# A change to a kernel

A Trainium2 kernel in raw Bass for eight cores. Each change is traced through the code before it is run; then its result is given, and at the end why.

## The inputs

From the reference program:

~~~python
D_MODEL = 1024
BATCH = 8
SEQ = 2048
DEPTH = 2
PLE_DIM = 256
HEAD_DIM = 64
N_HEADS_A = 8
N_HEADS_B = 8
N_KV_B = 2
DILATED_PATTERNS = ((128, 1), (512, 4), (2048, 16))
WINDOW_B = 128
NUM_BUCKETS = 32
MAX_DISTANCE = 1024
D_FF = ((8 * D_MODEL + 3 * 256 - 1) // (3 * 256)) * 256
RMS_EPS = 1e-6
NEG_INF = -1e30
WIDTH_A = N_HEADS_A * HEAD_DIM
WIDTH_BQ = N_HEADS_B * HEAD_DIM
WIDTH_BKV = N_KV_B * HEAD_DIM
IN_SPLITS = (WIDTH_A, WIDTH_A, WIDTH_A, WIDTH_BQ, WIDTH_BKV, WIDTH_BKV, D_MODEL, D_MODEL)
D_IN = sum(IN_SPLITS)
kernel_name = "hybrid_dilated_window_gqa_encoder"
def setup_inputs(seed: int = 0) -> dict:
    key = jax.random.key(seed)
    ks = jax.random.split(key, 24)
    f32 = jnp.float32
    def nrm(k_, shape, scale):
        return jax.random.normal(k_, shape, f32) * scale
    def gain(k_, shape):
        return 1.0 + 0.05 * jax.random.normal(k_, shape, f32)
    return {
        "x": nrm(ks[0], (BATCH, SEQ, D_MODEL), 1.0),
        "p": nrm(ks[1], (DEPTH, BATCH, SEQ, PLE_DIM), 1.0),
        "rel_table": nrm(ks[2], (NUM_BUCKETS, N_HEADS_A + N_HEADS_B), 0.1),
        "norm_mix_g": gain(ks[3], (DEPTH, D_MODEL)),
        "w_in": nrm(ks[4], (DEPTH, D_MODEL, D_IN), D_MODEL ** -0.5),
        "qnorm_a_g": gain(ks[5], (DEPTH, HEAD_DIM)),
        "knorm_a_g": gain(ks[6], (DEPTH, HEAD_DIM)),
        "qnorm_b_g": gain(ks[7], (DEPTH, HEAD_DIM)),
        "knorm_b_g": gain(ks[8], (DEPTH, HEAD_DIM)),
        "sink_b": nrm(ks[9], (DEPTH, N_HEADS_B), 0.5),
        "w_branch_a": nrm(ks[10], (DEPTH, WIDTH_A, D_MODEL), WIDTH_A ** -0.5),
        "w_branch_b": nrm(ks[11], (DEPTH, WIDTH_BQ, D_MODEL), WIDTH_BQ ** -0.5),
        "w_out": nrm(ks[12], (DEPTH, D_MODEL, D_MODEL), D_MODEL ** -0.5),
        "norm_ffn_g": gain(ks[13], (DEPTH, D_MODEL)),
        "w_ffn_gate": nrm(ks[14], (DEPTH, D_MODEL, D_FF), D_MODEL ** -0.5),
        "w_ffn_up": nrm(ks[15], (DEPTH, D_MODEL, D_FF), D_MODEL ** -0.5),
        "w_ffn_down": nrm(ks[16], (DEPTH, D_FF, D_MODEL), D_FF ** -0.5),
        "norm_ple_g": gain(ks[17], (DEPTH, D_MODEL)),
        "w_ple_gate": nrm(ks[18], (DEPTH, D_MODEL, D_MODEL), D_MODEL ** -0.5),
        "w_ple_proj": nrm(ks[19], (DEPTH, PLE_DIM, D_MODEL), PLE_DIM ** -0.5),
    }
~~~

## The kernel

This version passes the check below. Parts that the changes do not touch are left out, as marked.

~~~python
import numpy as np
import collections
from contextlib import ExitStack
import concourse.bass as bass
import concourse.mybir as mybir
from concourse.bass_utils import run_bass_kernel_spmd
F32 = mybir.dt.float32
BF16 = mybir.dt.bfloat16
AF = mybir.ActivationFunctionType
ALU = mybir.AluOpType
T = 2048
D = 1024
NCH = 8
TC = 512
NTC = 4
DFF = 2816
EPS = 1e-6
NEG = -30000.0
# ... lines 19 to 24 stand in the diff
        self.call = None
    def __getattr__(self, name):
        def f(*a, **k):
            self.call = (name, a, k)
            return self
# ... lines 30 to 35 left out
class Sched:
    ENG = ("pe", "act", "dve", "pool", "sp")
# ... lines 38 to 46 left out
    def _sem(self, key):
        if key not in self.sems:
            name = "s_" + "_".join(str(k) for k in (key if isinstance(key, tuple) else (key,)))
            self.sems[key] = self.stack.enter_context(self.nc.semaphore(name))
            self.count[key] = 0
        return self.sems[key]
# ... lines 53 to 65 left out
    def _waits(self, eng, toks, rawkeys):
# ... lines 67 to 70 left out
        for k, v in need.items():
            if k == eng and (eng == "pe" or k not in rawkeys):
                continue
            if self.waited[eng].get(k, 0) >= v:
                continue
            self.waited[eng][k] = v
            s = self._sem(k)
            self.prog[eng].append(lambda e, s=s, v=v: e.wait_ge(s, v))
# ... lines 79 to 85 left out
    def op(self, eng, fn, reads=(), writes=(), inc=True):
        toks = self._deps(reads, writes)
        raw = set()
        for r in reads:
            st = self.res.get(r)
            if st and st[0]:
                raw.add(st[0][0])
        self._waits(eng, toks, raw)
        s = self._sem(eng)
        call = _capture(fn)
        if inc:
            self.count[eng] += 1
            tok = (eng, self.count[eng])
            self.prog[eng].append(lambda e, c=call, s=s: getattr(e, c[0])(*c[1], **c[2]).then_inc(s, 1))
        else:
            tok = (eng, self.count[eng] + 1)
            self.prog[eng].append(lambda e, c=call: getattr(e, c[0])(*c[1], **c[2]))
        self._record(tok, reads, writes)
    def dma(self, eng, fn, chan, reads=(), writes=()):
        toks = [t for t in self._deps(reads, writes) if t[0] != chan]
        self._waits(eng, toks, set(k for k, _ in toks))
        s = self._sem(chan)
        self.count[chan] += 16
        tok = (chan, self.count[chan])
        call = _capture(fn)
        self.prog[eng].append(lambda e, c=call, s=s: getattr(e, c[0])(*c[1], **c[2]).then_inc(s, 16))
        self._record(tok, reads, writes)
# ... lines 113 to 131 left out
    def wait_all(self, eng, keys):
# ... lines 133 to 139 left out
        self._waits(eng, toks, set(k for k, _ in toks))
# ... lines 141 to 150 left out
def _emat():
    E = np.zeros((33, len(STRIPS), 512), np.float32)
    for si, (d, half, c0, width) in enumerate(STRIPS):
# ... lines 154 to 156 left out
        E[code, si, m] = 1.0
# ... lines 158 to 167 left out
def build(n_layers=2):
    nc = bass.Bass("TRN2", target_bir_lowering=False, dynamic_dma_scratch_size=4096)
    def din(name, shape):
        return nc.dram_tensor(name, list(shape), F32, kind="ExternalInput").ap()
    x_d = din("x", [D, T])
    p_d = din("p", [2, 256, T])
    w_in_d = din("w_in", [2, D, 4352])
    w_a_d = din("w_branch_a", [2, 512, D])
    w_b_d = din("w_branch_b", [2, 512, D])
    w_out_d = din("w_out", [2, D, D])
    w_g_d = din("w_ffn_gate", [2, D, DFF])
    w_u_d = din("w_ffn_up", [2, D, DFF])
    w_d_d = din("w_ffn_down", [2, DFF, D])
    w_pg_d = din("w_ple_gate", [2, D, D])
    w_pp_d = din("w_ple_proj", [2, 256, D])
    vecs_d = din("vecs", [128, 2 * NVL])
    tab_d = din("rel_table", [32, 16])
# ... lines 185 to 192 stand in the diff
    with ExitStack() as stack:
        def sb(name, shape, dt):
            return stack.enter_context(nc.sbuf_tensor(name, list(shape), dt))
        X = sb("X", [128, NTC, NCH, TC], F32)
        hT = sb("hT", [128, NCH, T], BF16)
        ring = [sb(f"ring{i}", [128, 4096], BF16) for i in range(3)]
        Ebuf = sb("Ebuf", [128, 8, EW], BF16)
        G = sb("G", [128, 22784], BF16)
        YP = sb("YP", [128, 11264], BF16)
# ... lines 202 to 210 left out
        psb = [stack.enter_context(nc.psum_tensor(f"ps{i}", [128, 512], F32)) for i in range(8)]
        S = Sched(nc, stack)
# ... lines 213 to 215 left out
        def ap(base, off, dims):
            return bass.AP(base.tensor, base.offset + off, [base.ap[0]] + [list(d) for d in dims])
        def Gv(off_bytes, nbytes, dt):
            a = G[:, off_bytes // 2:(off_bytes + nbytes) // 2]
            return a if dt == BF16 else a.bitcast(dt)
# ... lines 221 to 225 left out
        def hc(c, n):
            return hT[:, c, n * TC:(n + 1) * TC]
        qpad = [[Xb(0, (2 * b + u) * 4096, 4096, BF16) for u in range(2)] for b in range(2)]
        kbuf = [Xb(1, b * 5120, 5120, BF16) for b in range(2)]
        vst = [Xb(1, 10240 + i * 1024, 1024, BF16) for i in range(4)]
        acc = [Xb(2, u * 8192, 8192, F32) for u in range(2)]
        ob = [Xb(2, i * 2048, 2048, F32) for i in range(8)]
        qbT = Xb(3, 0, 16384, BF16).rearrange("p (c t) -> p c t", c=4)
        vt = Gv(0, 27136, BF16).rearrange("p (t f) -> p t f", f=256)
        kb = [Gv(27136 + u * 4096, 4096, BF16) for u in range(2)]
        vb = Gv(35328, 6144, BF16).rearrange("p (t f) -> p t f", f=192)
        Dn = [Gv(41472 + i * 2048, 2048, F32) for i in range(2)]
        mg = Gv(0, 16384, BF16).rearrange("p (c t) -> p c t", c=8)
        vx = Gv(16384, 8192, BF16).rearrange("p (k n) -> p k n", k=8)
# ... lines 240 to 246 stand in the diff
        P = [YP[:, 8192 + i * 512:8192 + (i + 1) * 512] for i in range(6)]
        WD = YP[:, 0:11264].rearrange("p (k n) -> p k n", k=11)
        R_X = lambda n: [("x", c, n) for c in range(NCH)]
# ... lines 250 to 256 stand in the diff
        K_GF = [("hid", n) for n in range(NTC)]
        K_GP = ["ppT", "wpp"]
        K_GS = [("Erev", i) for i in range(4)] + ["Emat", "Fsb"]
        K_Y1 = [("ya", n) for n in range(NTC)] + [("P", i) for i in range(6)]
# ... lines 261 to 271 left out
        def kp(src):
            return src.rearrange("(k p) n -> p k n", p=128)
        def W3(s, k, n, off=0):
            return ring[s][:, off:off + k * n].rearrange("p (k n) -> p k n", k=k)
        def parts_A(l, c, vh):
            def f(s):
                W = W3(s, 8, 512)
# ... lines 279 to 288 stand in the diff
            def f(s):
                W = W3(s, 8, 512)
                src = kp(w_in_d[l])
                return [(W[:, :, 0:256], src[:, :, 256:512]), (W[:, :, 256:512], src[:, :, 768:1024])]
            return f
# ... lines 294 to 305 stand in the diff
                src = kp(w_in_d[l])
                return [(W[:, w], src[:, :, 2304 + w * 1024 + i * 256:2304 + w * 1024 + (i + 1) * 256]) for w in range(2)]
            return f
        def wab_parts(W, l, i):
            out = [(W[:, 0:4, :], kp(w_a_d[l])[:, :, i * 512:(i + 1) * 512])]
            for u in range(2):
                out.append((W[u * 64:(u + 1) * 64, 4:8, :],
# ... lines 313 to 316 left out
        def parts_cols(src, l, c0, w):
            return lambda s: [(W3(s, 8, w), kp(src[l])[:, :, c0:c0 + w])]
        def parts_GU(l, fb, cb, w):
            def f(s):
                W = ring[s][:, 0:16 * w].rearrange("p (w k n) -> p w k n", w=2, k=8)
                f0 = fb * 1408 + cb
                return [(W[:, 0], kp(w_g_d[l])[:, :, f0:f0 + w]), (W[:, 1], kp(w_u_d[l])[:, :, f0:f0 + w])]
            return f
        GU = ((0, 256), (256, 256), (512, 256), (768, 256), (1024, 256), (1280, 128))
# ... lines 326 to 339 left out
        def wissue(s, reads=()):
            if seq_pos[0] >= len(seq):
                return
            key, parts = seq[seq_pos[0]]
# ... lines 344 to 352 left out
        class Fill:
# ... lines 354 to 360 left out
            def run(self, budget):
# ... lines 362 to 372 left out
        def norm_a(n):
            for c in range(NCH):
# ... lines 375 to 377 left out
                else:
                    S.op("dve", lambda e, c=c: e.tensor_tensor(out=hc(c, n), in0=xc(c, n), in1=xc(c, n), op=ALU.mult),
                         reads=[("x", c, n)], writes=[("h", c, n)])
        def norm_b(l, gcol, n):
            bk = bank8()
            for c in range(NCH):
                S.op("pe", lambda e, c=c: e.matmul(psb[bk][:, :], lhsT=ones_b, rhs=hc(c, n), start=(c == 0), stop=(c == NCH - 1)),
                     reads=[("h", c, n), "cst_b"], writes=[("ps", bk)], inc=(c == NCH - 1))
            ri = rot("scr", range(4))
            S.op("act", lambda e: e.activation(out=scr[ri][:, :], in_=psb[bk][:, :], func=AF.Ln, bias=1024.0 * EPS),
                 reads=[("ps", bk)], writes=[("scr", ri)])
            S.op("act", lambda e: e.activation(out=scr[ri][:, :], in_=scr[ri][:, :], func=AF.Exp, scale=-0.5),
                 reads=[("scr", ri)], writes=[("scr", ri)])
            for c in range(NCH):
                S.op("dve", lambda e, c=c: e.scalar_tensor_tensor(
# ... lines 393 to 399 stand in the diff
                    if k == 0:
                        st["b"] = banks()
# ... lines 402 to 408 stand in the diff
                        st["si"] = si
                        S.op("act", lambda e: e.activation(out=sqb[si][:, :], in_=psb[bk][:, :], func=AF.Square),
                             reads=[("ps", bk)], writes=[("sq", si)])
                return f
            def fin():
                b2 = stat()
                si, bk = st["si"], st["b"]
                S.op("pe", lambda e: e.matmul(psb[b2][:, :], lhsT=bones_b, rhs=sqb[si][:, :], start=True, stop=True),
                     reads=[("sq", si), "cst_b"], writes=[("ps", b2)])
                ri = rot("scr", range(4))
                S.op("act", lambda e: e.activation(out=scr[ri][:, :], in_=psb[b2][:, :], func=AF.Ln, bias=64.0 * EPS),
                     reads=[("ps", b2)], writes=[("scr", ri)])
                S.op("act", lambda e: e.activation(out=scr[ri][:, :], in_=scr[ri][:, :], func=AF.Exp, scale=-0.5),
                     reads=[("scr", ri)], writes=[("scr", ri)])
                for rows, out, tr, rk, wk in dst:
                    i0, i1 = psb[bk][rows, :], scr[ri][rows, :]
                    if tr:
                        i0 = i0.rearrange("p (s r) -> p s r", r=16)
                        i1 = i1.rearrange("p (s r) -> p s r", r=16)
                    S.op("dve", lambda e, i0=i0, i1=i1, out=out, rows=rows: e.scalar_tensor_tensor(
                        out=out, in0=i0, scalar=vd[rows, l * NVL + gcol:l * NVL + gcol + 1], in1=i1, op0=ALU.mult, op1=ALU.mult),
                        reads=[("ps", bk), ("scr", ri)] + rk + VD, writes=wk)
            return [(0.216, mm(k)) for k in range(8)], (0.216, fin)
        U0, U1, ALLP = slice(0, 64), slice(64, 128), slice(0, 128)
# ... lines 433 to 440 stand in the diff
        def weave(units):
            out = []
            pend = None
            for mms, fin in units:
                for i, m in enumerate(mms):
                    out.append(m)
                    if i == len(mms) // 2 and pend is not None:
                        out.append(pend)
                        pend = None
                if pend is not None:
                    out.append(pend)
                pend = fin
            if pend is not None:
                out.append(pend)
# ... lines 455 to 457 left out
        def k_unit(l, key, wcol, width, c, n, banks, stat):
            return qk_unit(l, key, wcol, width, n, 25, k_dst(c % 2, n), banks, stat)
        def v_unit(l, key, vh, tp, banks):
            st = {}
            def mm(i, k):
                def f():
                    if i == 0 and k == 0:
                        st["b"] = banks()
                    s = wslot(key)
                    W = W3(s, 8, 512)
                    bk = st["b"]
                    t = 2 * tp + i
                    S.op("pe", lambda e: e.matmul(psb[bk][:, i * 256:(i + 1) * 256], lhsT=hT[:, k, t * 128:(t + 1) * 128],
                                                  rhs=W[:, k, 256:512], start=(k == 0), stop=(k == 7)),
                         reads=[("w", s), ("h", k, t // 4)], writes=[("ps", bk)], inc=(k == 7 and i == 1))
                return f
# ... lines 474 to 486 stand in the diff
                            (U1, kb[1][U1, n * 512:(n + 1) * 512], False, [], [("kb", n)])], banks, stat)
        def vb_unit(l, tq, banks):
            st = {}
            def mm(i, k):
                def f():
                    if i == 0 and k == 0:
                        st["b"] = banks()
                    s = wslot(("KVB", l))
                    W = W3(s, 8, 256)
                    bk = st["b"]
                    t = 4 * tq + i
                    S.op("pe", lambda e: e.matmul(psb[bk][:, i * 128:(i + 1) * 128], lhsT=hT[:, k, t * 128:(t + 1) * 128],
                                                  rhs=W[:, k, 128:256], start=(k == 0), stop=(k == 7)),
                         reads=[("w", s), ("h", k, tq)], writes=[("ps", bk)], inc=(k == 7 and i == 3))
                return f
            def fin():
                bk = st["b"]
                src = psb[bk][:, :].rearrange("p (t f) -> p t f", f=128)
# ... lines 505 to 509 left out
        def vt_load(c, which, g):
            vh, co = divmod(c, 2)
            rd = [("vs", vh, tp) for tp in range(8)]
            def go(name, key, dst, off, dims):
                src = bass.AP(vs_t, vh * T * 256 + co * 128 + off, [list(d) for d in dims] + [[1, 128]])
# ... lines 515 to 534 left out
        def run_steps(steps, fill, look):
            n = len(steps)
            slots = {}
            for i in range(n + look):
                if i < n:
                    st = steps[i]
# ... lines 541 to 543 left out
                    ps = rot("P", range(6))
                    slots[i] = ps
                    q = st["qk"]
                    for j, (lhsT, rhs, c0, c1, rd) in enumerate(q):
                        S.op("pe", lambda e, lhsT=lhsT, rhs=rhs, c0=c0, c1=c1: e.matmul(
                            psb[bk][:, c0:c1], lhsT=lhsT, rhs=rhs, start=True, stop=True),
                            reads=rd, writes=[("ps", bk)], inc=(j == len(q) - 1))
                    S.op("act", lambda e: e.activation(out=P[ps][:, :], in_=psb[bk][:, :], func=AF.Exp),
                         reads=[("ps", bk)], writes=[("P", ps)])
# ... lines 553 to 559 stand in the diff
                    ps = slots[i - look]
                    g = st["group"]
                    if "bank" not in g:
                        g["bank"] = rot("O", OB)
# ... lines 564 to 566 left out
                    ob_ = g["bank"]
                    pvs = st["pv"]
                    for j, (lhsT, c0, c1, oap, rd) in enumerate(pvs):
                        first = not g.get("started")
                        g["started"] = True
                        S.op("pe", lambda e, lhsT=lhsT, c0=c0, c1=c1, oap=oap, first=first, last=(st["last"] and j == len(pvs) - 1): e.matmul(
                            oap(psb[ob_][:, :]), lhsT=lhsT, rhs=P[ps][:, c0:c1], start=first, stop=last, skip_group_check=True),
                            reads=[("P", ps)] + rd, writes=[("ps", ob_)], inc=(j == len(pvs) - 1))
                    if st["last"]:
                        g["post"](ob_)
        def e_rep(h, off, width, rep):
            return Ebuf[:, h, off:off + width].unsqueeze(1).broadcast_to([128, rep, width])
        def pair_steps(l, c, fin_hook):
            buf = c % 2
            kk = kbuf[buf]
            KALL = [("k", buf, n) for n in range(NTC)] + [("kp", buf)]
            steps = []
            def q_rd(u, ns):
                return [("q", buf, u, n) for n in ns] + [("q0", buf, u)]
            def vcol(u):
                return slice(128, 256) if u == 0 else slice(0, 128)
            for u in range(2):
                h = 2 * c + u
                for r0 in range(0, 16, 4):
                    qk, pv = [], []
# ... lines 592 to 608 stand in the diff
                    g = {}
# ... lines 610 to 622 stand in the diff
                        ns = set([max(128 * j - 64, 0) // 512, min(128 * j + 63, T - 1) // 512])
                        return [("k", buf, n) for n in ns] + [("kp", buf)] + q_rd(u, [Q])
                    def vrd(j):
                        return [("vt1", j // 4), "vtones"]
                    v1 = lambda j: vt[:, j, vcol(u)]
                    a = 4 * Q
                    sa = dict(qk=[(k1(a + 4), p1q(3), 0, 128, k1rd(a + 4)), (k1(a), p1q(0), 128, 256, k1rd(a)),
# ... lines 630 to 646 stand in the diff
                                ns = set([max(512 * j - 256, 0) // 512, min(512 * j + 255, T - 1) // 512])
# ... lines 648 to 654 stand in the diff
                             reads=[("ps", ob_), ("acc", u, Q)], writes=[("acc", u, Q)])
                        if u == 1:
                            di = rot("D", range(2))
                            S.op("act", lambda e: e.activation(out=Dn[di][U0, :], in_=acc[0][U1, sl], func=AF.Ln),
                                 reads=[("acc", 0, Q)], writes=[("D", di)])
                            S.op("act", lambda e: e.activation(out=Dn[di][U1, :], in_=acc[1][U0, sl], func=AF.Ln),
                                 reads=[("acc", 1, Q)], writes=[("D", di)])
# ... lines 662 to 671 stand in the diff
            return steps
        def b_steps(l, fill_of, pre_of, batch_of):
            steps = []
            pend = []
            def fin(items):
                for b, oi in items:
                    di = rot("D", range(2))
                    for u, src, dst in ((0, U1, U0), (1, U0, U1)):
                        S.op("act", lambda e, u=u, src=src, dst=dst, di=di, oi=oi: e.activation(
                            out=Dn[di][dst, :], in_=ob[oi[u]][src, :], func=AF.Ln),
                            reads=[("ob", oi[u])], writes=[("D", di)])
                    S.op("act", lambda e, di=di: e.activation(out=Dn[di][:, :], in_=Dn[di][:, :], func=AF.Exp, scale=-1.0),
                         reads=[("D", di)], writes=[("D", di)])
                    for u, rows in ((0, U0), (1, U1)):
                        yv = qbT[rows, :, b * 128:(b + 1) * 128]
# ... lines 687 to 693 stand in the diff
                    kts = [kt for kt in (b - 1, b, b + 1) if 0 <= kt < 16]
                    g = {}
                    def init(ob_, u=u):
                        S.op("pe", lambda e: e.matmul(psb[ob_][:, :], lhsT=sel_b[u], rhs=sink[u][:, :], start=True, stop=False, skip_group_check=True),
                             reads=["cst_b", ("sink", u)], writes=[("ps", ob_)])
                    g["init"] = init
                    def post(ob_, u=u, b=b, oi=oi):
                        i = rot("ob", range(8))
                        oi[u] = i
                        S.op("dve", lambda e: e.tensor_copy(out=ob[i][:, :], in_=psb[ob_][:, :]), reads=[("ps", ob_)], writes=[("ob", i)])
                        if u == 1:
                            pend.append((b, oi))
                            if batch_of(b):
                                fin(list(pend))
                                del pend[:]
                    g["post"] = post
                    for kt in kts:
# ... lines 711 to 719 stand in the diff
                        steps.append(st)
            return steps
        def merge_units(l, h, banks):
            out = []
            for m in range(8):
                for n2 in range(2):
                    n = 2 * h + n2
                    st = {}
                    def mm(which, k, m=m, n2=n2, n=n, st=st):
                        def f():
                            if k == 0:
                                st[which] = banks()
                            bk = st[which]
                            if which in ("Ga", "Gb"):
                                s = wslot(("G", l, h, m // 2))
                                W = ring[s][:, 0:4096].rearrange("p (w k n) -> p w k n", w=2, k=8)
                                lhsT = W[:, 0 if which == "Ga" else 1, k, (m % 2) * 128:(m % 2 + 1) * 128]
                                rhs, rd, last = hc(k, n), [("w", s), ("h", k, n)], k == 7
                            else:
                                if m < 4:
                                    W, wk = vx, "vx"
                                else:
                                    s = wslot(("WA", l, h))
                                    W, wk = W3(s, 8, 512), ("w", s)
                                kk = k if which == "A" else 4 + k
                                lhsT = W[:, kk, (m % 4) * 128:(m % 4 + 1) * 128]
# ... lines 746 to 752 stand in the diff
                            if not last:
                                return
                            if which in ("Ga", "Gb"):
                                ri = rot("scr", range(4))
                                st["r" + which[1]] = ri
                                S.op("act", lambda e: e.activation(out=scr[ri][:, :], in_=psb[bk][:, :], func=AF.Tanh, scale=0.5),
                                     reads=[("ps", bk)], writes=[("scr", ri)])
                            else:
                                ri = st["r" + which.lower()]
                                S.op("dve", lambda e: e.scalar_tensor_tensor(
                                    out=scr[ri][:, :], in0=scr[ri][:, :], scalar=1.0, in1=psb[bk][:, :], op0=ALU.add, op1=ALU.mult),
# ... lines 764 to 784 left out
        def wout_units(l, h, banks, order):
            out = []
            for wo, n2, ms, release in order:
                for m2 in ms:
                    st = {}
                    def mm(k, wo=wo, n2=n2, m2=m2, st=st, rel=(release and m2 == ms[-1])):
                        def f():
                            if k == 0:
                                st["b"] = banks()
                            s = wslot(("WO", l, h, wo))
                            bk = st["b"]
                            n = 2 * h + n2
                            ml = m2 - 4 * wo
                            W = W3(s, 8, 512)
                            S.op("pe", lambda e: e.matmul(psb[bk][:, :], lhsT=W[:, k, ml * 128:(ml + 1) * 128],
                                                          rhs=mg[:, k, n2 * 512:(n2 + 1) * 512], start=(k == 0), stop=(k == 7)),
                                 reads=[("w", s), ("mg", n2)], writes=[("ps", bk)], inc=(k == 7))
                            if k == 7:
                                S.op("dve", lambda e: e.scalar_tensor_tensor(
                                    out=xc(m2, n), in0=psb[bk][:, :], scalar=0.5, in1=xc(m2, n), op0=ALU.mult, op1=ALU.add),
                                    reads=[("ps", bk), ("x", m2, n)], writes=[("x", m2, n)])
                                if rel:
                                    wdone(("WO", l, h, wo))
# ... lines 808 to 846 left out
        for si_ in range(4):
            bk = bank8()
            S.op("pe", lambda e, bk=bk, si_=si_: e.matmul(
                psb[bk][0:16, :], lhsT=tabf[0:33, :], rhs=Emat[0:33, si_ * 512:(si_ + 1) * 512], start=True, stop=True),
                reads=["Emat", "tabf", "tabf32"], writes=[("ps", bk)])
# ... lines 852 to 888 stand in the diff
                run_all(weave([q_unit(l, ("A", l, 0), 0, 512, 0, n, bank8, bank8), k_unit(l, ("A", l, 0), 128, 512, 0, n, bank8, bank8),
                               v_unit(l, ("A", l, 0), 0, 2 * n, bank8), v_unit(l, ("A", l, 0), 0, 2 * n + 1, bank8)]))
            def clear_x0():
                S.alias(K_X0, R_X(0))
                for b in range(2):
                    S.op("pool", lambda e, b=b: e.memset(qpad[b][0][U1, :], 0.0), reads=["pser"], writes=[("q0", b, 0), "pser"])
                    S.op("pool", lambda e, b=b: e.memset(qpad[b][1][U0, :], 0.0), reads=["pser"], writes=[("q0", b, 1), "pser"])
            def clear_x1():
                S.alias(K_X1, R_X(1))
                for b in range(2):
                    S.op("pool", lambda e, b=b: e.memset(kbuf[b].rearrange("p (a t) -> p a t", a=10)[:, 0:10:9, :], 0.0), reads=["pser"], writes=[("kp", b), "pser"])
# ... lines 900 to 961 left out
            steps = []
# ... lines 963 to 1013 left out
            per = len(mu) // 8
# ... lines 1015 to 1030 left out
            def gu_half(fb, cb, w, mi, fi, half):
                key = ("GU", l, fb, cb)
# ... lines 1033 to 1097 left out
            def ple(n):
                for m2 in range(NCH):
                    mb, mi = divmod(m2, 4)
                    s = wslot(("PG", l, mb))
                    W = W3(s, 8, 512)
# ... lines 1103 to 1156 left out
        S.wait_all("sp", [("y", n, hh) for n in range(NTC) for hh in range(2)])
# ... lines 1158 to 1220 left out
~~~

## The check

Each version is built for the chip and then run in the instruction-level simulator with its race detector on. The run must end, and the outputs must be finite and agree with the reference within bounds. A version can fail by a data race, a semaphore race, a deadlock, NaN or inf, wrong values, a read of memory that it has not written, or a refusal by the build. The simulator fills memory that was never written with NaN and refuses most reads of bytes that still belong to an earlier tile.

## Change 1, to the kernel above

~~~diff
--- before.py
+++ after.py
@@ -19,6 +19,8 @@
 NVL = 36
 STRIPS = [(1, 64, 64, 256), (4, 64, 64, 256), (16, 64, 0, 128), (1, 128, 128, 384)]
 SBASE = [0, 256, 512, 640]
+PER = [384, 384, 256, 512]
+FBASE = [0, 3072, 6144, 8192]
 EW = 1024
 class _Rec:
     def __init__(self):
@@ -185,8 +187,7 @@
     cst_d = din("cst", [128, 512])
     emat_d = din("emat", [33, 4 * 512])
     y_d = nc.dram_tensor("y", [D, T], F32, kind="ExternalOutput").ap()
-    f_t = nc.dram_tensor("fscr", [16, 4 * 512], BF16, kind="Internal")
-    f_d = f_t.ap()
+    f_t = nc.dram_tensor("fscr", [1, 12288], BF16, kind="Internal")
     xs_d = nc.dram_tensor("xscr", [D, T], F32, kind="Internal").ap()
     vs_t = nc.dram_tensor("vscr", [2, T, 256], BF16, kind="Internal")
     vs_d = vs_t.ap()
@@ -240,7 +241,7 @@
         hid = Gv(0, 45056, BF16).rearrange("p (n f t) -> p n f t", n=4, f=11)
         ppT = Gv(0, 8192, BF16).rearrange("p (c t) -> p c t", c=2)
         WPP = Gv(11264, 4096, BF16).rearrange("p (k n) -> p k n", k=2)
-        Erev = Gv(27136, 16384, BF16).rearrange("p (h j) -> p h j", h=8)
+        Erev = Gv(20480, 24576, BF16)
         Emat = Gv(0, 8192, F32)
         Fsb = Gv(8192, 4096, BF16)
         yaT = YP[:, 0:8192].rearrange("p (c t) -> p c t", c=4)
@@ -250,7 +251,7 @@
         K_X0 = [("q", b, u, n) for b in range(2) for u in range(2) for n in range(NTC)] + [("q0", b, u) for b in range(2) for u in range(2)]
         K_X1 = [("k", b, n) for b in range(2) for n in range(NTC)] + [("kp", b) for b in range(2)] + [("vst", i) for i in range(4)]
         K_X2 = [("acc", u, Q) for u in range(2) for Q in range(4)] + [("ob", i) for i in range(8)]
-        K_X3 = [("qb", n) for n in range(NTC)]
+        K_X3 = [("qb", b) for b in range(16)]
         VT = [("vt1", q) for q in range(5)] + [("vt2", j) for j in range(5)] + ["vt3"]
         K_G1 = VT + ["vtones", ("kb", 0), ("kb", 1), ("kb", 2), ("kb", 3), "kb0", "vb", "vbones"] + [("D", i) for i in range(2)]
         K_G2 = [("mg", n) for n in range(2)] + ["vx"]
@@ -279,10 +280,7 @@
                 src = kp(w_in_d[l])
                 out = [(W[:, :, 0:128], src[:, :, c * 128:(c + 1) * 128]),
                        (W[:, :, 128:256], src[:, :, 512 + c * 128:512 + (c + 1) * 128])]
-                for e in range(2):
-                    for u in range(2):
-                        c0 = 1024 + (2 * vh + e) * 128 + u * 64
-                        out.append((W[:, :, 256 + e * 128 + (1 - u) * 64:256 + e * 128 + (2 - u) * 64], src[:, :, c0:c0 + 64]))
+                out.append((W[:, :, 256:512], src[:, :, 1024 + vh * 256:1280 + vh * 256]))
                 return out
             return f
         def parts_A2(l):
@@ -294,12 +292,7 @@
         def parts_KVB(l):
             return lambda s: [(W3(s, 8, 256), kp(w_in_d[l])[:, :, 2048:2304])]
         def parts_QB(l):
-            def f(s):
-                W = ring[s][:, 0:4096].rearrange("p (k c u e) -> p k c u e", k=8, c=4, u=2)
-                src = kp(w_in_d[l])
-                return [(W[:, :, cq, u, :], src[:, :, 1536 + u * 256 + cq * 64:1536 + u * 256 + (cq + 1) * 64])
-                        for u in range(2) for cq in range(4)]
-            return f
+            return parts_cols(w_in_d, l, 1536, 512)
         def parts_G(l, i):
             def f(s):
                 W = ring[s][:, 0:4096].rearrange("p (w k n) -> p w k n", w=2, k=8)
@@ -393,7 +386,7 @@
                     out=hc(c, n), in0=xc(c, n), scalar=vd[:, l * NVL + gcol + c:l * NVL + gcol + c + 1], in1=scr[ri][:, :],
                     op0=ALU.mult, op1=ALU.mult),
                     reads=[("x", c, n), ("scr", ri)] + VD, writes=[("h", c, n)])
-        def qk_unit(l, key, wcol, width, n, gcol, dst, banks, stat):
+        def qk_unit(l, key, wcol, width, n, gcol, dst, banks, stat, split=False):
             st = {}
             def mm(k):
                 def f():
@@ -402,7 +395,8 @@
                     s = wslot(key)
                     W = W3(s, 8, width)
                     bk = st["b"]
-                    S.op("pe", lambda e: e.matmul(psb[bk][:, :], lhsT=W[:, k, wcol:wcol + 128], rhs=hc(k, n), start=(k == 0), stop=(k == 7)),
+                    lhsT = ap(W[:, k, :], wcol, [[256, 2], [1, 64]]) if split else W[:, k, wcol:wcol + 128]
+                    S.op("pe", lambda e: e.matmul(psb[bk][:, :], lhsT=lhsT, rhs=hc(k, n), start=(k == 0), stop=(k == 7)),
                          reads=[("w", s), ("h", k, n)], writes=[("ps", bk)], inc=(k == 7))
                     if k == 7:
                         si = rot("sq", range(4))
@@ -433,8 +427,7 @@
         def q_dst(buf, n):
             out = []
             for u, rows in ((0, U0), (1, U1)):
-                v = qpad[buf][u][rows, n * 512:(n + 1) * 512].rearrange("p (r s) -> p s r", r=16)
-                out.append((rows, v, True, [], [("q", buf, u, n)]))
+                out.append((rows, qpad[buf][u][rows, n * 512:(n + 1) * 512], False, [], [("q", buf, u, n)]))
             return out
         def k_dst(buf, n):
             return [(ALLP, kbuf[buf][:, 256 + n * 512:256 + (n + 1) * 512], False, [], [("k", buf, n)])]
@@ -474,13 +467,15 @@
             def fin():
                 bk = st["b"]
                 vi = rot("vst", range(4))
-                S.op("act", lambda e: e.copy(out=vst[vi][:, :], in_=psb[bk][:, :]), reads=[("ps", bk)], writes=[("vst", vi)])
+                ov = ap(vst[vi], 64, [[128, 4], [-64, 2], [1, 64]])
+                iv = psb[bk][:, :].rearrange("p (a u f) -> p a u f", a=4, u=2)
+                S.op("act", lambda e: e.copy(out=ov, in_=iv), reads=[("ps", bk)], writes=[("vst", vi)])
                 dst = vs_d[vh].rearrange("(t p) f -> p t f", p=128)[:, 2 * tp:2 * tp + 2, :]
                 src = vst[vi].rearrange("p (t f) -> p t f", t=2)
                 S.dma("sp", lambda e: e.dma_start(out=dst, in_=src), ("vstc", vi), reads=[("vst", vi)], writes=[("vs", vh, tp)])
             return [(0.108, mm(i, k)) for i in range(2) for k in range(8)], (0.0, fin)
         def qb_unit(l, cc, n, banks, stat):
-            return qk_unit(l, ("QB", l), cc * 128, 512, n, 26, [(ALLP, qbT[:, cc, n * 512:(n + 1) * 512], False, [], [("qb", n)])], banks, stat)
+            return qk_unit(l, ("QB", l), cc * 64, 512, n, 26, [(ALLP, qbT[:, cc, n * 512:(n + 1) * 512], False, [], [("qb", b) for b in range(4 * n, 4 * n + 4)])], banks, stat, True)
         def kb_unit(l, n, banks, stat):
             return qk_unit(l, ("KVB", l), 0, 256, n, 27,
                            [(U0, kb[0][U0, n * 512:(n + 1) * 512], False, [], [("kb", n)]),
@@ -553,7 +548,7 @@
                     a, b, ev = st["ev"]
                     pv = P[ps][:, :].rearrange("p (a b) -> p a b", a=a)
                     S.op("dve", lambda e: e.tensor_tensor(out=pv, in0=pv, in1=ev, op=ALU.mult),
-                         reads=[("P", ps), "Ebuf"], writes=[("P", ps)])
+                         reads=[("P", ps), ("E", st["e"])], writes=[("P", ps)])
                     fill.run(st["fill"])
                 if i >= look:
                     st = steps[i - look]
@@ -592,17 +587,18 @@
                     for rr in range(4):
                         r = r0 + rr
                         lhsT = ap(kk, 256 + r, [[16, 128]])
-                        rhs = ap(qpad[buf][u], 32 * r, [[512, 4], [1, 32]])
+                        rhs = ap(qpad[buf][u], r, [[16, 128]])
                         qk.append((lhsT, rhs, rr * 128, (rr + 1) * 128, KALL + q_rd(u, range(4))))
                         pv.append((vt[:, 37 + r, vcol(u)], rr * 128, (rr + 1) * 128,
                                    lambda b, rr=rr: b[:, rr * 128:(rr + 1) * 128], ["vt3", "vtones"]))
                     def post(ob_, u=u, r0=r0):
-                        av = ap(acc[u], r0 * 32, [[32, 4], [512, 4], [1, 32]])
-                        S.op("dve", lambda e: e.tensor_copy(out=av, in_=psb[ob_][:, :].rearrange("p (a q s) -> p a q s", a=4, q=4)),
+                        av = ap(acc[u], r0, [[16, 128], [1, 4]])
+                        iv = ap(psb[ob_][:, :], 0, [[1, 128], [128, 4]])
+                        S.op("dve", lambda e: e.tensor_copy(out=av, in_=iv),
                              reads=[("ps", ob_)], writes=[("acc", u, Q) for Q in range(4)])
                         if u == 1 and r0 == 12:
                             fin_hook("p3")
-                    steps.append(dict(qk=qk, pv=pv, ev=(4, 128, e_rep(h, 512, 128, 4)), group={"post": post}, last=True))
+                    steps.append(dict(qk=qk, pv=pv, ev=(4, 128, e_rep(h, 512, 128, 4)), e=2, group={"post": post}, last=True))
             for Q in range(4):
                 for u in range(2):
                     h = 2 * c + u
@@ -610,13 +606,13 @@
                     qv = qpad[buf][u]
                     qo = 512 * Q
                     def p1q(b):
-                        return ap(qv, qo + 8 * b, [[32, 16], [1, 8]])
+                        return qv[:, qo + 128 * b:qo + 128 * b + 128]
                     def p1q2(b):
-                        return ap(qv, qo + 8 * b, [[8, 2], [32, 16], [1, 8]])
+                        return qv[:, qo + 128 * b:qo + 128 * b + 256]
                     def p1o(b):
-                        return lambda bk, b=b: ap(bk, 8 * b, [[32, 16], [1, 8]])
+                        return lambda bk, b=b: bk[:, 128 * b:128 * b + 128]
                     def p1o2(b):
-                        return lambda bk, b=b: ap(bk, 8 * b, [[8, 2], [32, 16], [1, 8]])
+                        return lambda bk, b=b: bk[:, 128 * b:128 * b + 256]
                     def k1(j):
                         return ap(kk, 256 + 128 * j - 64, [[1, 128]])
                     def k1rd(j):
@@ -630,17 +626,17 @@
                                   (k1(a + 1), p1q2(0), 256, 512, k1rd(a + 1))],
                               pv=[(v1(a + 4), 0, 128, p1o(3), vrd(a + 4)), (v1(a), 128, 256, p1o(0), vrd(a)),
                                   (v1(a + 1), 256, 512, p1o2(0), vrd(a + 1))],
-                              ev=(2, 256, e_rep(h, 0, 256, 2)), group=g, last=False)
+                              ev=(2, 256, e_rep(h, 0, 256, 2)), e=0, group=g, last=False)
                     sb_ = dict(qk=[(k1(a + 2), p1q2(1), 0, 256, k1rd(a + 2)), (k1(a + 3), p1q2(2), 256, 512, k1rd(a + 3))],
                                pv=[(v1(a + 2), 0, 256, p1o2(1), vrd(a + 2)), (v1(a + 3), 256, 512, p1o2(2), vrd(a + 3))],
-                               ev=(2, 256, e_rep(h, 0, 256, 2)), group=g, last=False)
+                               ev=(2, 256, e_rep(h, 0, 256, 2)), e=0, group=g, last=False)
                     steps += [sa, sb_]
                     for r0 in (0, 2):
                         qk, pv = [], []
                         for rr in range(2):
                             r = r0 + rr
-                            qa = ap(qv, qo + 32 * r, [[128, 4], [1, 32]])
-                            oa = lambda bk, r=r: ap(bk, 32 * r, [[128, 4], [1, 32]])
+                            qa = ap(qv, qo + r, [[4, 128]])
+                            oa = lambda bk, r=r: ap(bk, r, [[4, 128]])
                             for hf, j in ((0, Q + 1), (1, Q)):
                                 c0 = rr * 256 + hf * 128
                                 lhsT = ap(kk, r + 512 * j, [[4, 128]])
@@ -648,7 +644,7 @@
                                 rd = [("k", buf, n) for n in ns] + [("kp", buf)] + q_rd(u, [Q])
                                 qk.append((lhsT, qa, c0, c0 + 128, rd))
                                 pv.append((vt[:, 17 + 4 * j + r, vcol(u)], c0, c0 + 128, oa, [("vt2", j), "vtones"]))
-                        steps.append(dict(qk=qk, pv=pv, ev=(2, 256, e_rep(h, 256, 256, 2)), group=g, last=(r0 == 2)))
+                        steps.append(dict(qk=qk, pv=pv, ev=(2, 256, e_rep(h, 256, 256, 2)), e=1, group=g, last=(r0 == 2)))
                     def post(ob_, u=u, Q=Q):
                         sl = slice(Q * 512, (Q + 1) * 512)
                         S.op("dve", lambda e: e.tensor_tensor(out=acc[u][:, sl], in0=psb[ob_][:, :], in1=acc[u][:, sl], op=ALU.add),
@@ -662,10 +658,9 @@
                             S.op("act", lambda e: e.activation(out=Dn[di][:, :], in_=Dn[di][:, :], func=AF.Exp, scale=-1.0),
                                  reads=[("D", di)], writes=[("D", di)])
                             for uu, rows in ((0, U0), (1, U1)):
-                                yv = yaT[rows, c, sl].rearrange("p (s r) -> p r s", r=16)
+                                yv = yaT[rows, c, sl]
                                 S.op("dve", lambda e, uu=uu, rows=rows, yv=yv: e.tensor_tensor(
-                                    out=yv, in0=acc[uu][rows, sl].rearrange("p (r s) -> p r s", r=16),
-                                    in1=Dn[di][rows, :].rearrange("p (r s) -> p r s", r=16), op=ALU.mult),
+                                    out=yv, in0=acc[uu][rows, sl], in1=Dn[di][rows, :], op=ALU.mult),
                                     reads=[("acc", uu, Q), ("D", di)], writes=[("ya", Q)])
                             fin_hook(Q)
                     g["post"] = post
@@ -687,7 +682,7 @@
                         S.op("dve", lambda e, u=u, rows=rows, yv=yv, di=di, oi=oi: e.tensor_tensor(
                             out=yv, in0=ob[oi[u]][rows, :].rearrange("p (c t) -> p c t", c=4),
                             in1=Dn[di][rows, :].rearrange("p (c t) -> p c t", c=4), op=ALU.mult),
-                            reads=[("ob", oi[u]), ("D", di)], writes=[("qb", b // 4)])
+                            reads=[("ob", oi[u]), ("D", di)], writes=[("qb", b)])
             for b in range(16):
                 oi = {}
                 for u in range(2):
@@ -711,9 +706,9 @@
                         sh = 128 * (1 - (kt - b))
                         ev = Ebuf[:, 4 * u:4 * u + 4, 640 + sh:640 + sh + 128]
                         st = dict(qk=[(kb[u][:, kt * 128:(kt + 1) * 128], qbT[:, :, b * 128:(b + 1) * 128], 0, 512,
-                                       [("kb", kt // 4), "kb0", ("qb", b // 4)])],
+                                       [("kb", kt // 4), "kb0", ("qb", b)])],
                                   pv=[(vb[:, kt, 0:128] if u == 0 else vb[:, kt, 64:192], 0, 512, lambda bk: bk[:, :], ["vb", "vbones"])],
-                                  ev=(4, 128, ev), group=g, last=(kt == kts[-1]))
+                                  ev=(4, 128, ev), e=3, group=g, last=(kt == kts[-1]))
                         st["fill"] = fill_of(b)
                         if u == 0 and kt == kts[0]:
                             st["pre"] = lambda b=b: pre_of(b)
@@ -746,7 +741,7 @@
                                 if which == "A":
                                     rhs, rd = yaT[:, k, n * 512:(n + 1) * 512], [wk, ("ya", n)]
                                 else:
-                                    rhs, rd = qbT[:, k, n * 512:(n + 1) * 512], [wk, ("qb", n)]
+                                    rhs, rd = qbT[:, k, n * 512:(n + 1) * 512], [wk] + [("qb", b) for b in range(4 * n, 4 * n + 4)]
                                 last = k == 3
                             S.op("pe", lambda e: e.matmul(psb[bk][:, :], lhsT=lhsT, rhs=rhs, start=(k == 0), stop=last),
                                  reads=rd, writes=[("ps", bk)], inc=last)
@@ -852,37 +847,33 @@
             S.op("act", lambda e, bk=bk, si_=si_: e.activation(
                 out=Fsb[0:16, si_ * 512:(si_ + 1) * 512], in_=psb[bk][0:16, :], func=AF.Exp),
                 reads=[("ps", bk)], writes=["Fsb"])
-        S.dma("sp", lambda e: e.dma_start(out=f_d[:, :], in_=Fsb[0:16, :]), "c_f", reads=["Fsb"], writes=["fscr"])
-        for si_, (d_, half_, c0_, width_) in enumerate(STRIPS):
-            hs = 8 if si_ == 3 else 0
-            src = bass.AP(f_t, hs * 2048 + si_ * 512, [[1, 128], [2048, 8], [1, width_]])
-            S.dma("sp", lambda e, si_=si_, width_=width_, src=src: e.dma_start(
-                out=Erev[:, :, SBASE[si_]:SBASE[si_] + width_], in_=src),
-                ("c_e", si_), reads=["fscr"], writes=[("Erev", si_)])
         for n in range(1, NTC):
             load_x(x_v, n, [])
+        for si_ in (2, 0, 1, 3):
+            per, hs = PER[si_], 8 if si_ == 3 else 0
+            dst = bass.AP(f_t, FBASE[si_], [[per, 8], [1, per]])
+            S.dma("sp", lambda e, si_=si_, dst=dst, per=per, hs=hs: e.dma_start(
+                out=dst, in_=Fsb[hs:hs + 8, si_ * 512:si_ * 512 + per]), ("c_f", si_), reads=["Fsb"], writes=[("fscr", si_)])
+        for si_ in (2, 0, 1, 3):
+            run = 7 * PER[si_] + STRIPS[si_][3]
+            src = bass.AP(f_t, FBASE[si_], [[1, 128], [1, run]])
+            S.dma("sp", lambda e, si_=si_, run=run, src=src: e.dma_start(
+                out=Erev[:, FBASE[si_]:FBASE[si_] + run], in_=src), ("c_e", si_), reads=[("fscr", si_)], writes=[("Erev", si_)])
         wissue(1, [("x", 0, 1)])
         wissue(2, [("x", 0, 2)])
-        def flip(eng, si_, obase, idx):
-            b_ = SBASE[si_]
+        def flip(eng, si_):
             width_ = STRIPS[si_][3]
-            src = ap(Erev[:, :, b_:b_ + width_], width_ - 1 + idx[0], [list(Erev.ap[1])] + idx[1])
-            nel = 1
-            for st_, ct_ in idx[1]:
-                nel *= ct_
-            dst = Ebuf[:, :, obase:obase + nel]
-            if len(idx[1]) == 2:
-                dst = dst.rearrange("p h (a b) -> p h a b", a=idx[1][0][1])
+            src = ap(Erev, FBASE[si_] + width_ - 1, [[PER[si_], 8], [-1, width_]])
+            dst = Ebuf[:, :, SBASE[si_]:SBASE[si_] + width_]
             if eng == "act":
-                S.op("act", lambda e: e.copy(out=dst, in_=src), reads=[("Erev", si_)], writes=["Ebuf"])
+                S.op("act", lambda e: e.copy(out=dst, in_=src), reads=[("Erev", si_)], writes=[("E", si_)])
             else:
-                S.op("dve", lambda e: e.tensor_copy(out=dst, in_=src), reads=[("Erev", si_)], writes=["Ebuf"])
+                S.op("dve", lambda e: e.tensor_copy(out=dst, in_=src), reads=[("Erev", si_)], writes=[("E", si_)])
         def flips():
-            flip("act", 2, 512, (0, [[-1, 128]]))
-            for hf in range(2):
-                flip("act", 0, hf * 128, (-128 * hf, [[-1, 16], [-16, 8]]))
-                flip("dve", 1, 256 + hf * 128, (-128 * hf, [[-1, 4], [-4, 32]]))
-            flip("act", 3, 640, (0, [[-1, 384]]))
+            flip("act", 2)
+            flip("dve", 0)
+            flip("act", 1)
+            flip("dve", 3)
         for l in range(n_layers):
             last_layer = l == n_layers - 1
             def upfront(n):
~~~

### Trace

1. The diff, in order.
- `PER`, `FBASE`: strip pitches and bases. `f_t` becomes `[1, 12288]`, and `f_d` goes.
- `Erev`: from G bytes 27136..43520 to 20480..45056, flat.
- `K_X3`: 16 per-block keys `("qb", b)`.
- `parts_A`, `parts_QB`: weight columns land in natural order.
- `qk_unit`: a `split` lhsT. `q_dst`: q is stored in token order.
- `v_unit.fin`: the head swap moves into the PSUM copy. `qb_unit`: column `cc * 64`, split, block keys.
- `run_steps`: E read under `("E", st["e"])`.
- `pair_steps`: q, output, `acc` and `yaT` patterns become token-ordered. `b_steps`, `merge_units`: new keys.
- Startup: x loads move ahead of the table DMAs. There are four stores and four loads, and the flips are natural-order.

2. Table sizes. Strips 0 and 1 take 8*384 = 3072 elements each, strip 2 takes 8*256 = 2048 and strip 3 takes 8*512 = 4096. The bases are then 0, 3072, 6144, 8192 and the end is 12288, which matches `f_t`. Erev needs 24576 bytes from 20480, ending at 45056; G holds 45568. Emat and Fsb end at 12288, so neither meets Erev.

3. Does a load run outside its strip? The last index is 127 + run - 1. Strip 0: run 7*384+256 = 2944, last 3070 < 3072. Strip 2: run 1920, last 2046 < 2048. Strip 3: run 3968, last 4094 < 4096. All of it was stored from `Fsb[hs:hs + 8, ...]`, and Fsb rows 0..15 are fully written by the Exp. Strip 3 takes rows 8..15, as before.

4. Flip. Partition p of Erev at `FBASE + h*PER + i` holds F[h, p+i]. The source starts at width-1 and steps by -1, so Ebuf column j holds F[h, p+width-1-j]. With p+width-1 at most 382 for strip 0 and 510 for strip 3, no head reads its neighbour. The part of the last head that is not loaded (column width and up) is never read. Destination widths 256, 256, 128, 384 at 0, 256, 512, 640 fill `EW` = 1024.

5. Table DMA ordering. `dma` drops only tokens of its own channel. The store uses `("c_f", si_)` and the load `("c_e", si_)`, so the load keeps its wait on `("fscr", si_)` at 16, a full count. Each flip reads `("Erev", si_)`, written by that load. Moving the x loads earlier on SP adds no wait that depends on the table, and x's old position did not supply Fsb's wait: the stores read "Fsb" explicitly. No cycle appears.

6. E keys. The consumers are columns 512.. with e=2, 0.. with e=0, 256.. with e=1, and 640.. with e=3. Each matches the strip its flip writes. A DVE flip followed by a DVE multiply is a read of the last writer's token, so `raw` contains "dve" and the wait is kept.

7. V order. W column 256 + e*128 + u*64 now holds head u of pair e. PSUM column i*256 + e*128 + u*64 is group a = 2i+e in `iv`. `ov` puts it at 64 + 128a - 64u, so u=0 goes to the second 64 and u=1 to the first. The old `(1 - u) * 64` layout gave the same. The highest index is 64+384+63 = 511 and the lowest is 0, inside the 512 elements of `vst`. ScalarE reads PSUM fp32 and writes bf16 to SBUF, a legal pair.

8. QB weights. The lhsT for cc covers columns cc*64 + 256*u + e. These are the source columns 1536 + u*256 + cc*64 + e that were gathered before. cc=3 reaches 192+256+63 = 511. `ap` keeps W's partition step and k offset. The stationary operand now has two free dimensions, 2 by 64, for 128 columns. Does the builder take that? An operand is a start address with step and count pairs in later dimensions, and the Trainium skill's SBUF page describes exactly that encoding. A shape check in the builder is not printed, so some risk stays. `parts_cols` is defined later in `build`, but the sequence calls it after definition on the only plausible order; those lines are left out.

9. Dilation 16. Query r + 16s is read by `r, [[16, 128]]`, ending at 15+2032 = 2047. PSUM column rr*128 + s is read as [s][rr] and written to acc at r0 + 16s + rr. First trip r0=0 and last trip r0=12 cover all residues. Both patterns have shape 128 by 4.

10. Dilation 1. At Q=0, `k1(4)` starts at token 448 and meets block 3 (384..511) in E columns 0..127; `k1(0)` starts at -64 and meets block 0 in columns 128..255. `k1(1)` at 64 meets blocks 0 and 1, the same two offsets. `p1q2(2)` ends at 512. The outputs use the same token columns. The old flip order undid a residue ordering of q; both are gone together.

11. Dilation 4. Queries `qo + r, [[4, 128]]` end at 3+508 = 511, and outputs scatter at `r, [[4, 128]]`. The keys are `r + 512*j` step 4, unchanged. E columns 256..511 split into 128+128 for hf 0 and 1. The four residues fill the bank. Only the first matmul of the group has start, so the bank's bits are cleared once, then columns overwrite or add.

12. Finish. The DVE add takes a token-ordered PSUM slice and acc slice; `yaT` takes acc times Dn, all contiguous 512. q columns read for Q come from n=Q, so `q_rd(u, [Q])` still names their writer.

13. qb keys. `qb_unit` n writes blocks 4n..4n+3. Step b reads `qbT[:, :, b*128:...]` under `("qb", b)`, and `fin` writes exactly block b under it. The merge for n reads four keys, 4n..4n+3, covering 512 columns. A batch of `fin` no longer waits on neighbouring blocks' matmuls, whose bytes are disjoint. `K_X3` carries all 16 into the aliases.

14. Erev's move. Does it meet something new? vt spans 0..27136, so tiles 40..52 now share bytes with Erev. Emat and Fsb already shared vt's bytes, and Dn and kb shared Erev's, so the transfer goes by `K_GS`, which still lists all four Erev keys. A ones memset in vt placed before the flips would be a race, but the alias call, that memset and the call of `flips()` stand in left-out lines. Nothing printed shows that order.

15. Weighing. Every printed index map composes to the old arithmetic, and each renamed key has a matching writer. The riskiest new access is Erev over vt's tail, covered as far as printed by `K_GS = [("Erev", i) for i in range(4)] + ...`. After it comes the two-dimensional stationary operand, a possible build refusal. No certain fault was found, so a pass is forecast.

Verdict before the run: it passes the check (chance of passing: 75 in 100).

### Result

The version was refused by the build.

~~~text
AssertionError: matmul: the stationary operand (lhsT) lowers to [[4096, 128], [256, 2], [1, 64]], which must be a [K, M] pattern with exactly one free dimension (got 3 dims including the partition dim); slice or rearrange lhsT so its free dims merge (the compiler back end: "RHS AP can only have one free dimension")
  line 1206, in kernel: _NC_CACHE["nc"] = build(2)
  line 1150, in build: @block.tensor
  line 1153, in _: f(e)
  line 104, in <lambda>: self.prog[eng].append(lambda e, c=call: getattr(e, c[0])(*c[1], **c[2]))
~~~

## Trying a fix

Step 8 named this possible refusal. `[[4096, 128], [256, 2], [1, 64]]` is `qk_unit`'s split lhsT: 4096 is the ring row and `[256, 2], [1, 64]` its two free dimensions, where one is allowed. `parts_QB` must gather each pair's 128 columns contiguously again, with `cc * 128`.

~~~diff
--- before.py
+++ after.py
@@ -293,5 +293,10 @@
             return lambda s: [(W3(s, 8, 256), kp(w_in_d[l])[:, :, 2048:2304])]
         def parts_QB(l):
-            return parts_cols(w_in_d, l, 1536, 512)
+            def f(s):
+                W = ring[s][:, 0:4096].rearrange("p (k c u e) -> p k c u e", k=8, c=4, u=2)
+                src = kp(w_in_d[l])
+                return [(W[:, :, cq, u, :], src[:, :, 1536 + u * 256 + cq * 64:1536 + u * 256 + (cq + 1) * 64])
+                        for u in range(2) for cq in range(4)]
+            return f
         def parts_G(l, i):
             def f(s):
@@ -387,5 +392,5 @@
                     op0=ALU.mult, op1=ALU.mult),
                     reads=[("x", c, n), ("scr", ri)] + VD, writes=[("h", c, n)])
-        def qk_unit(l, key, wcol, width, n, gcol, dst, banks, stat, split=False):
+        def qk_unit(l, key, wcol, width, n, gcol, dst, banks, stat):
             st = {}
             def mm(k):
@@ -396,5 +401,5 @@
                     W = W3(s, 8, width)
                     bk = st["b"]
-                    lhsT = ap(W[:, k, :], wcol, [[256, 2], [1, 64]]) if split else W[:, k, wcol:wcol + 128]
+                    lhsT = W[:, k, wcol:wcol + 128]
                     S.op("pe", lambda e: e.matmul(psb[bk][:, :], lhsT=lhsT, rhs=hc(k, n), start=(k == 0), stop=(k == 7)),
                          reads=[("w", s), ("h", k, n)], writes=[("ps", bk)], inc=(k == 7))
@@ -476,5 +481,5 @@
             return [(0.108, mm(i, k)) for i in range(2) for k in range(8)], (0.0, fin)
         def qb_unit(l, cc, n, banks, stat):
-            return qk_unit(l, ("QB", l), cc * 64, 512, n, 26, [(ALLP, qbT[:, cc, n * 512:(n + 1) * 512], False, [], [("qb", b) for b in range(4 * n, 4 * n + 4)])], banks, stat, True)
+            return qk_unit(l, ("QB", l), cc * 128, 512, n, 26, [(ALLP, qbT[:, cc, n * 512:(n + 1) * 512], False, [], [("qb", b) for b in range(4 * n, 4 * n + 4)])], banks, stat)
         def kb_unit(l, n, banks, stat):
             return qk_unit(l, ("KVB", l), 0, 256, n, 27,
~~~

Every projection lhsT is now one contiguous run of 128 columns, and the ring view k, c, u, e puts head pair cc at `cc * 128`, as in the passing kernel. No space is added. The build stopped in the tensor block, so refusals in other engines' blocks may still be hidden, such as the negative output step in `v_unit`. Erev over vt's tail also remains unproven. A pass is still more likely than not. Chance of passing: 77 in 100.

The patched version passed the check.

The run confirms that the gathered `parts_QB` with contiguous lhsT columns cures the fault for the check; the patched version was not run on a chip. It gives up the single 512-column load of the QB weights for eight pieces, while the rest of the change stays. The run also clears the forecast's two doubts as far as the check goes: the negative output step in `v_unit` and Erev over vt's tail. No other printed lhsT needs mending.

## Why change 1 failed

The rule that decides the case comes from the build's message: outside `perf_mode=DoubleRow`, which this matmul does not use, a stationary operand's free dimensions must merge into one. Two runs of 64 columns merge only when the step between them is 64. Before the change, the `(k c u e)` layout of `parts_QB` gave that step, because the DMA placed the u = 0 and u = 1 halves of each `cq` side by side in the slot.

On a chip. The build refuses this version, so no program exists and nothing reaches a chip.

The trace in hindsight. Step 10 holds up; the step that went wrong is step 8. It found the right operand, "two free dimensions, 2 by 64", asked whether the builder takes it, and answered from the SBUF page's general encoding of an operand as step and count pairs. That encoding says what an instruction can carry, not what lhsT may be. Step 8 left "some risk", and step 15 ranked the operand behind the Erev overlap. The refusal was named as possible but not forecast.

The printed code gave a hint: the kernel before the change spent eight DMA pieces in `parts_QB` to place the halves side by side, and each other matmul lhsT printed is a run of columns or a single stepped run such as `[[16, 128]]`. Moving operands and outputs did carry more, such as `[[512, 4], [1, 32]]` in that kernel.

Step 14 speaks of tiles 40..52 sharing bytes with Erev. Against `vt` with 512 bytes per tile, 20480 / 512 = 40 and 27136 / 512 = 53, so that count is right. Its remark that Dn already shared Erev's bytes holds for `Dn[0]` only. `Dn[1]` starts at byte 43520, exactly where Erev ended before the change, so its overlap with the new Erev (43520..45056) is new and the step missed it. The patched version keeps that overlap and passes the check, so it is not the fault.

To carry over. When a change gives a matmul's lhsT a new access pattern, as by moving a weight gather from the DMA into it, work out the lowered pattern of that lhsT and, unless the matmul uses `perf_mode=DoubleRow`, check that its free dimensions merge into one, since this builder then requires exactly one for the stationary operand.
